# A change to a kernel

A Trainium2 kernel in raw Bass. Each change is traced through the code before it is run; then its result is given, and at the end why.

## The inputs

From the reference program:

~~~python
D_MODEL = 1024
BATCH = 1
SEQ = 1024
DEPTH = 2
DEC_BATCH = 8
DEC_SEQ = 1
PAST_LEN = 256
PAGE_SIZE = 128
N_EVEN = (DEPTH + 1) // 2
N_ODD = DEPTH // 2
MIX_WIDTH = D_MODEL
A_WIDTH = MIX_WIDTH // 2
A_GROUPS = 4
A_GROUP_DIM = A_WIDTH // A_GROUPS
A_CHUNK = 128
B_HEADS = 4
B_HEAD_DIM = (MIX_WIDTH // 2) // B_HEADS
B_WIDTH = B_HEADS * B_HEAD_DIM
B_CONV = 4
B_CHUNK = 64
C_HEADS = 8
C_HEAD_DIM = MIX_WIDTH // (2 * C_HEADS)
C_VDIM = 2 * C_HEAD_DIM
C_QBLOCK = 128
D_FF = ((8 * D_MODEL // 3 + 127) // 128) * 128
FFN_CONV = 3
EPS = 1e-6
EVEN_IN = 2 * A_WIDTH + 4 * B_WIDTH + 2 * B_HEADS
EVEN_SPLITS = [A_WIDTH, 2 * A_WIDTH, 2 * A_WIDTH + 3 * B_WIDTH, 2 * A_WIDTH + 4 * B_WIDTH, 2 * A_WIDTH + 4 * B_WIDTH + B_HEADS]
ODD_IN = 3 * MIX_WIDTH
kernel_name = "hybrid_gmlp_gdn_diffattn_step"
~~~

The reference program's inputs, by name, type and shape:

~~~text
x_prompt: float32 [1, 1024, 1024]
x_sample: float32 [8, 1, 1024]
cache_k: float32 [1, 20, 128, 8, 2, 64]
cache_v: float32 [1, 20, 128, 8, 128]
page_table: int32 [8, 2]
state_gdn: float32 [1, 8, 4, 128, 128]
state_gdn_conv: float32 [1, 8, 3, 1536]
state_ffn_conv: float32 [2, 8, 2, 2816]
norm_mix_pre: float32 [2, 1024]
norm_mix_post: float32 [2, 1024]
norm_ffn_pre: float32 [2, 1024]
norm_ffn_post: float32 [2, 1024]
w_in_even: float32 [1, 1024, 3080]
a_v_norm: float32 [1, 512]
a_w_s: float32 [1, 4, 128, 128]
a_b_s: float32 [1, 4, 128]
b_conv_w: float32 [1, 4, 1536]
b_a_log: float32 [1, 4]
b_dt_bias: float32 [1, 4]
b_out_norm: float32 [1, 128]
w_out_even: float32 [1, 1024, 1024]
w_in_odd: float32 [1, 1024, 3072]
c_lambda: float32 [1, 4, 64]
c_subln: float32 [1, 128]
w_out_odd: float32 [1, 1024, 1024]
w_ffn_gate: float32 [2, 1024, 2816]
w_ffn_up: float32 [2, 1024, 2816]
w_ffn_conv: float32 [2, 3, 2816]
b_ffn_conv: float32 [2, 2816]
w_ffn_down: float32 [2, 2816, 1024]
~~~

## The kernel

This version passes the check below. Parts that the changes do not touch are left out, as marked.

~~~python
import math
from contextlib import ExitStack
import numpy as np
import concourse.bass as bass
from concourse import mybir
ALU = mybir.AluOpType
ACT = mybir.ActivationFunctionType
F32 = mybir.dt.float32
F32R = mybir.dt.float32r
I32 = mybir.dt.int32
AX_X = mybir.AxisListType.X
P = 128
# ... lines 13 to 16 left out
TOK = PROMPT + SAMPLES
CH = TOK // 3
NCHUNK = PROMPT // P
FF = 2816
FT = FF // P
GROUPS = FT // 2
HEADS_B = 4
HEADS_C = 8
EPS = 1e-6
MASKED = -1e30
PAGES = 2
PAST = PAGES * P
LAM_INIT = 0.8 - 0.6 * math.exp(-0.3)
C_ID, C_INCL, C_STRICT, C_ONE = 0, 128, 256, 384
C_LEVEL = 512
C_SEL = C_LEVEL + 7 * 128
C_RESET = C_SEL + 8 * 128
C_DIST = C_RESET + PROMPT
C_SLOPE = C_DIST + PROMPT
C_SBIAS = C_SLOPE + HEADS_C
C_PAIR = C_SBIAS + PAST + 1
# ... lines 38 to 44 stand in the diff
    c[:, C_ID:C_ID + P] = np.eye(P)
    c[:, C_INCL:C_INCL + P] = i[:, None] <= i[None, :]
    c[:, C_STRICT:C_STRICT + P] = i[:, None] < i[None, :]
    c[:, C_ONE:C_ONE + P] = 1.0
# ... lines 49 to 54 stand in the diff
    dist = (np.arange(PROMPT) - (PROMPT - P))[None, :] - i[:, None]
    c[:, C_DIST:C_DIST + PROMPT] = np.where(dist <= 0, dist, MASKED)
    slopes = np.exp2(-8.0 * np.arange(1, HEADS_C + 1, dtype=np.float32) / HEADS_C).astype(np.float32)
    c[:, C_SLOPE:C_SLOPE + HEADS_C] = slopes
    head = (i // SAMPLES) % HEADS_C
# ... lines 60 to 64 left out
        first = C_HEAD + HEAD_COLS * h
        c[:, first], c[:, first + 1], c[:, first + 2] = slopes[h], -slopes[h], 64.0 ** -0.5 / slopes[h]
    return c
class Steps:
    def __init__(self, eng, sem, base=0):
        self.eng, self.sem, self.base, self.n = eng, sem, base, 0
# ... lines 71 to 92 left out
def ones_times(pe, T, r, src, first=True, last=True):
    for c in range(3):
        ins = pe.matmul(T.ps[:, 3 * r + c, 0:CH], T.con[:, C_ONE:C_ONE + P], src[:, c * CH:(c + 1) * CH],
                        start=first, stop=last)
# ... lines 97 to 102 left out
    def __init__(self, sem, T, bufs):
        self.T, self.bufs = T, bufs
        self.squared, self.summed = [sem("squared0"), sem("squared1")], [sem("summed0"), sem("summed1")]
# ... lines 106 to 112 left out
def stage_load_x(nc, T, x_prompt, x_sample, gains, consts):
    with ExitStack() as ctx:
        sb = lambda n, s, d=F32: ctx.enter_context(nc.sbuf_tensor("ld_" + n, s, d))
        sem = lambda n: nc.alloc_semaphore("ld_" + n)
        R = 4
        xin, xs, grow = sb("xin", [P, R, D]), sb("xs", [SAMPLES, D]), sb("grow", [8, D])
        const_in, small_in, landed = sem("const_in"), sem("small_in"), [sem(f"landed{r}") for r in range(R)]
        turned, moved = ([sem(f"{n}{r}") for r in range(R)] for n in ("turned", "moved"))
# ... lines 121 to 124 left out
            def _(sp):
                sp.dma_start(T.con[:], consts[:, 0:512]).then_inc(const_in, 16)
                with sp.Fori(0, NCHUNK // R) as i:
                    for r in range(R):
                        sp.wait_ge(turned[r], i)
                        sp.dma_start(xin[:, r, :], src[bass.ds(R * i + r, 1), :, :].rearrange("a p d -> p (a d)")
                                     ).then_inc(landed[r], 16)
                sp.dma_start(xs[:], x_sample.rearrange("b s d -> (b s) d")).then_inc(small_in, 16)
                for n, g in enumerate(gains):
                    sp.dma_start(grow[2 * n:2 * n + 2, :], g).then_inc(small_in, 16)
# ... lines 135 to 167 left out
    def __init__(self, nc, T, name, gain_row=None):
        sem = lambda n: nc.alloc_semaphore(name + n)
        self.T, self.gain_row, self.bufs = T, gain_row, None
        self.scaled, self.hi_done = sem("scaled"), sem("hi_done")
        self.lo_done = [sem("lo_done0"), sem("lo_done1")]
# ... lines 173 to 206 left out
        sb = lambda n, s, d=F32: ctx.enter_context(nc.sbuf_tensor(name + n, s, d))
        sem = lambda n: nc.alloc_semaphore(name + n)
# ... lines 209 to 251 left out
            def _(dve):
                steps = Steps(dve, dve_own)
                if post:
                    dve.wait_ge(root1, 1)
                    for k in range(KD):
                        steps.done(dve.tensor_tensor(T.acc[:, k, :], T.acc[:, k, :], rstd[:], ALU.mult))
                        dve.wait_ge(x_in[k % 4], 16 * (k // 4 + 1))
                        dve.scalar_tensor_tensor(out=T.acc[:, k, :], in0=T.acc[:, k, :],
                                                 scalar=T.gain[:, k, post_row:post_row + 1],
                                                 in1=xold[:, k % 4, :], op0=ALU.mult, op1=ALU.add).then_inc(x_new, 1)
            @block.gpsimd
            def _(pool):
                feed.first_gpsimd(pool)
            @block.tensor
            def _(pe):
                if post:
                    ones_times(pe, T, 0, T.sqsum[:]).then_inc(summed1, 1)
                for k in range(KD):
                    pe.wait_ge(squared, k + 1)
                    ones_times(pe, T, 1, sq[:, k % 2, :], k == 0, k == KD - 1).then_inc(summed2, 1)
class WeightFeed:
    SLOTS = 4
    def __init__(self, nc, T, name, matrices, column, buf, half):
        sem = lambda n: nc.alloc_semaphore(name + n)
        self.landed = [sem(f"landed{b}") for b in range(2)]
        self.hi, self.lo, self.made = ([sem(f"{n}{j}") for j in range(self.SLOTS)] for n in ("hi", "lo", "made"))
        self.raw = [T.wraw[:, 2048 * b:2048 * b + 2048].rearrange("p (k n) -> p k n", k=KD) for b in range(2)]
        self.slot_h, self.slot_l = ([t[:, 1024 * j:1024 * j + 1024].rearrange("p (k n) -> p k n", k=KD)
                                     for j in range(self.SLOTS)] for t in (T.wh, T.wl))
        self.w = [m.rearrange("(k p) m -> p k m", p=P) for m in matrices]
        self.column, self.buf, self.half = column, buf, half
        self.users = [[j for j in range(self.SLOTS) if buf(j) == b] for b in range(2)]
    def source(self, j):
        return self.raw[self.buf(j)][:, :, P * self.half(j):P * self.half(j) + P]
    def load(self, sp, i):
        for b in range(2):
            for j in self.users[b]:
                sp.wait_ge(self.lo[j], i)
            sp.dma_start(self.raw[b], self.w[b][:, :, bass.ds(self.column(b, i), 256)]).then_inc(self.landed[b], 16)
# ... lines 291 to 310 left out
    def __init__(self, nc, T, name, w):
        self.raw = [T.wraw[:, 1024 * r:1024 * r + 1024].rearrange("p (k n) -> p k n", k=KD) for r in range(4)]
        self.landed = [nc.alloc_semaphore(f"{name}landed{r}") for r in range(4)]
        self.w = w.rearrange("(k p) (m n) -> m p k n", p=P, n=P)
    def load(self, sp, m):
        sp.dma_start(self.raw[m % 4], self.w[m]).then_inc(self.landed[m % 4], 16)
    def first(self, sp):
        for m in range(4):
            self.load(sp, m)
class HeadWeights:
    def __init__(self, nc, T, w_in):
        self.raw = [T.wraw[:, 1024 * b:1024 * b + 1024].rearrange("p (k n) -> p k n", k=KD) for b in range(2)]
        self.landed = [nc.alloc_semaphore(f"at_w_landed{b}") for b in range(2)]
        self.w = w_in.rearrange("(k p) m -> p k m", p=P)
    def load_first(self, sp, b):
        sp.dma_start(self.raw[b], self.w[:, :, D * (1 + b):D * (1 + b) + P]).then_inc(self.landed[b], 16)
class QkvConv:
    TAPS, ROWS, KEEP = 4, 3 * SAMPLES + 4, 3 + SAMPLES
    FIRST, LAST = 2, 5
    BEFORE, AFTER = ACT.Gelu_apprx_tanh, ACT.Silu
    def __init__(self, w_conv, state, out_prompt, out_sample):
        self.w_conv, self.state, self.out_prompt, self.out_sample = w_conv, state, out_prompt, out_sample
def stage_project(nc, T, name, source, feed, m_tiles, out_scratch=None, tail=None, conv=None, summed=True):
# ... lines 334 to 336 left out
    PAD = 3
    with ExitStack() as ctx:
        sb = lambda n, s, d=F32: ctx.enter_context(nc.sbuf_tensor(name + n, s, d))
        sem = lambda n: nc.alloc_semaphore(name + n)
# ... lines 341 to 345 left out
        landed, hi, lo, made = feed.landed, feed.hi, feed.lo, feed.made
# ... lines 347 to 354 left out
        if conv is not None:
            M, ROWS, KEEP, TAPS = 3 * HEADS_B, conv.ROWS, conv.KEEP, conv.TAPS
# ... lines 357 to 570 left out
        sb = lambda n, s, d=F32: ctx.enter_context(nc.sbuf_tensor(name + n, s, d))
        sem = lambda n: nc.alloc_semaphore(name + n)
# ... lines 573 to 579 left out
        rows_in, turned, prm_done = sem("rows_in"), sem("turned"), sem("prm_done")
# ... lines 581 to 585 left out
        out_done, keep_turned, keep_moved = sem("out_done"), sem("keep_turned"), sem("keep_moved")
# ... lines 587 to 589 left out
        rows = ((slice(0, 2048), raw_d[0:ROWS, :]), (slice(2048, FF), sb("more_rows", [ROWS, FF - 2048])[:]))
# ... lines 591 to 594 left out
        cut = lambda t, k, c: t[:, k, CH * c:CH * c + CH]
# ... lines 596 to 811 left out
                def tile(t, g):
                    act.wait_ge(made[2 * t], g + 1)
                    act.wait_ge(kept, 2 * g + t)
                    act.wait_ge(conved, 2 * g + t)
                    act.activation(chunks(gate[:, 2:2 + TOK]), region(T.ps, 0), ACT.Copy).then_inc(gate_in, 1)
# ... lines 817 to 1496 left out
    T = Trunk()
    sb = lambda n, s, d=F32: ctx.enter_context(nc.sbuf_tensor(n, s, d))
    T.ps = ctx.enter_context(nc.psum_tensor("ps", [P, 8, 512], F32))
    T.wraw = sb("wraw", [P, 6144])
    T.con, T.eps = sb("con_sb", [P, 512]), sb("eps", [P, 1])
    T.ident = T.con[:, C_ID:C_ID + P]
    T.one = sb("one", [P, 1])
    T.gain = sb("gain", [P, KD, 8])
    T.acc = sb("acc", [P, KD, TOK])
    T.sqsum = sb("sqsum", [P, TOK])
    return T
class split_weights:
    def __init__(self, nc, T, name, columns):
        self.ctx, self.nc, self.T, self.name, self.columns = ExitStack(), nc, T, name, columns
    def __enter__(self):
        self.T.wh = self.ctx.enter_context(self.nc.sbuf_tensor(self.name + "wh", [P, self.columns], F32R))
        self.T.wl = self.ctx.enter_context(self.nc.sbuf_tensor(self.name + "wl", [P, self.columns], F32R))
# ... lines 1514 to 1516 left out
    def __init__(self, nc, T, name):
        self.ctx, self.nc, self.T, self.name = ExitStack(), nc, T, name
    def __enter__(self):
        self.T.hh = self.ctx.enter_context(self.nc.sbuf_tensor(self.name + "hi", [P, KD, TOK], F32R))
        self.T.hl = self.ctx.enter_context(self.nc.sbuf_tensor(self.name + "lo", [P, KD, TOK], F32R))
    def __exit__(self, *exc):
        return self.ctx.__exit__(*exc)
def over(ap, n):
    return ap.unsqueeze(1).to_broadcast([ap.shape[0], n, ap.shape[-1]])
def per_column(ap, w):
    return ap.unsqueeze(2).to_broadcast([ap.shape[0], ap.shape[1], w])
class TileFeed:
    SLOTS = 2
    def __init__(self, nc, T, name, w, tiles, column):
        sem = lambda n: nc.alloc_semaphore(name + n)
        self.landed, self.hi, self.lo = [sem("landed0"), sem("landed1")], sem("hi"), sem("lo")
        self.raw = [T.wraw[:, 1024 * b:1024 * b + 1024].rearrange("p (k n) -> p k n", k=KD) for b in range(2)]
        self.w, self.tiles, self.column = w.rearrange("(k p) m -> p k m", p=P), tiles, column
# ... lines 1535 to 1537 left out
    def load(self, sp, n):
        if n >= 2:
            sp.wait_ge(self.lo, n - 1)
        sp.dma_start(self.raw[n % 2], self.w[:, :, self.column(n):self.column(n) + P]).then_inc(self.landed[n % 2], 16)
# ... lines 1542 to 1555 left out
E_V, E_U, E_CONV, E_GATES, E_Z, E_TILES = 0, 4, 8, 20, 21, 25
def even_column(n):
    first = ((E_V, 4), (E_U, 0), (E_CONV, 8), (E_GATES, 24), (E_Z, 20))
# ... lines 1559 to 1565 stand in the diff
    with ExitStack() as ctx:
        sb = lambda n, s, d=F32: ctx.enter_context(nc.sbuf_tensor("ev_" + n, s, d))
        sem = lambda n: nc.alloc_semaphore("ev_" + n)
        pre, rstd1, col = sb("pre", [P, 2, PAD + TOK]), sb("rstd", [P, TOK]), sb("col", [P, 3])
# ... lines 1570 to 1601 left out
        turned, vt_moved, mixed_made, mix_moved, mix_own = (
# ... lines 1603 to 1610 left out
        bank = lambda n, c: T.ps[:, (3 * n + c) % 4, 0:CH]
        cut = lambda ap, c: ap[:, c * CH:(c + 1) * CH]
        loads = lambda n: n // 2 + 1 + (n % 2 == 0 and n >= E_GATES)
# ... lines 1614 to 1620 left out
        with nc.Block() as block:
            @block.sync
            def _(sp):
# ... lines 1624 to 1629 left out
                for n in range(2, E_TILES):
                    if n == E_GATES:
                        sp.wait_ge(t_zero, 1)
                        for j in range(2):
                            sp.dma_start(feed.raw[n % 2][:, :, 32 * j:32 * j + HEADS_B],
                                         feed.w[:, :, even_column(n) + HEADS_B * j:even_column(n) + HEADS_B * j + HEADS_B]
                                         ).then_inc(feed.landed[n % 2], 16)
                    else:
                        feed.load(sp, n)
                    if n == 2:
# ... lines 1640 to 1643 left out
                        sp.dma_start(gain, v_gain.rearrange("(g p) -> p g", p=P), allow_slow_non_contiguous=True
# ... lines 1645 to 1650 stand in the diff
                sp.wait_ge(n_scaled, 2 * HEADS_B)
                sp.dma_start(reset[:, 0:PROMPT], consts[:, C_RESET:C_RESET + PROMPT]).then_inc(reset_in, 16)
# ... lines 1653 to 1904 left out
            def _(pool):
                source.gpsimd(pool)
                for s in range(1, last_step + 1):
                    if s + 1 < E_TILES:
                        pool.wait_ge(unit_made, 3 * s)
                        feed.lo_half(pool, s + 1)
                        if s + 1 == E_GATES - 2:
                            pool.wait_ge(feed.lo, s + 2)
                            pool.memset(feed.raw[0], 0.0).then_inc(t_zero, 1)
                    if convolved(s - 1):
# ... lines 1915 to 1930 stand in the diff
        lt, kbe = (sb(n, [P, 3, H, P]) for n in "lt kbe".split())
        pt = sb("pt", [P, 4, H, P])
        lc, am = sb("lc", [P, H, B]), sb("am", [P, 2, SMALL, H, B])
        tc, ttc = sb("tc", [P, 3, H, B]), sb("ttc", [P, 3, H, B])
        p1, p5 = sb("p1", [P, H, B]), sb("p5", [P, H, B])
        ta, p6 = sb("ta", [P, H, 2 * B]), sb("p6", [P, H, 2 * B])
        bank = [T.ps[:, n, :].rearrange("p (h n) -> p h n", h=H) for n in range(8)]
        small = [T.ps[:, n, 0:H * B].rearrange("p (h n) -> p h n", h=H) for n in range(8)]
        wide = T.ps[:, 6, 0:H * 2 * B].rearrange("p (h n) -> p h n", h=H)
        cols = lambda c: slice(P * c, P * c + P)
        Q = lambda c, h: qkv[:, h, cols(c)]
# ... lines 1942 to 1948 stand in the diff
        lc_done, masked, qe_done, scaled, k_taken, v_taken = (
            sem(n) for n in "lc_done masked qe_done scaled k_taken v_taken".split())
        p1_made, p1_moved, merged, updated, turned = (sem(n) for n in "p1_made p1_moved merged updated turned".split())
        p5_made, p5_moved, r5_made, r5_moved = (sem(n) for n in "p5_made p5_moved r5_made r5_moved".split())
# ... lines 1953 to 1975 stand in the diff
                def spread_gates(c):
# ... lines 1977 to 1981 left out
                        pe.wait_ge(s_updated, c - 3)
# ... lines 1983 to 1989 stand in the diff
                    pe.transpose(T.ps[:, 2, 0:64], gates[:, cols(c)], T.ident[0:64, 0:64]).then_inc(spread, 1)
# ... lines 1991 to 2001 left out
                def turn_keys(c):
                    pe.wait_ge(lt_done, c + 1)
                    for h in heads:
                        ins = pe.transpose(bank[3][:, h, :], K(c, h), T.ident)
                    ins.then_inc(k_turned, 1)
                def turn_values(c):
                    pe.wait_ge(pt_done, c + 1)
                    for h in heads:
                        ins = pe.transpose(bank[2][:, h, :], V(c, h), T.ident)
                    ins.then_inc(v_turned, 1)
                def off_block(c, l):
                    pe.wait_ge(updated, SMALL * c + l)
                    pe.wait_ge(masked, c + 1)
                    for h in heads:
                        for j in range(NB):
                            ins = pe.matmul(small[4][rows(j), h, :], am[rows(j), c % 2, l, h, :], tc[rows(j), c % 3, h, :],
                                            start=True, stop=True, tile_position=(B * j, B * j))
                    ins.then_inc(p1_made, 1)
                def merge(c, l):
                    pe.wait_ge(p1_moved, (SMALL - 1) * c + l)
                    pe.wait_ge(turned, SMALL * c + l)
                    for h in heads:
                        for j in range(NB):
                            ins = pe.matmul(small[5][rows(j), h, :], ttc[rows(j), c % 3, h, :], p1[rows(j), h, :],
                                            start=True, stop=True, tile_position=(B * j, B * j))
                    ins.then_inc(merged, 1)
                def off_32(c):
                    pe.wait_ge(updated, SMALL * c + SMALL)
                    if c:
                        pe.wait_ge(tt_done, c)
                    for h in heads:
                        for j in (0, 2):
                            ins = pe.matmul(small[6][rows(j + 1), h, :], lt[rows(j), c % 3, h, rows(j + 1)],
                                            tc[rows(j), c % 3, h, :], start=True, stop=True, tile_position=(B * j, B * j + B))
                    ins.then_inc(p5_made, 1)
                def merge_32(c):
                    pe.wait_ge(p5_moved, c + 1)
                    pe.wait_ge(turned, SMALL * c + SMALL)
                    for h in heads:
                        for j in (0, 2):
                            pe.matmul(small[6][rows(j), h, :], p5[rows(j + 1), h, :], ttc[rows(j + 1), c % 3, h, :],
                                      start=True, stop=True, tile_position=(B * j + B, B * j))
                        ins = pe.matmul(small[6][rows(1), h, :], ttc[rows(1), c % 3, h, :], p5[rows(1), h, :],
# ... lines 2045 to 2066 left out
                def solve(c):
                    x = c % 2
                    pe.wait_ge(w2_moved, c + 1)
# ... lines 2070 to 2075 stand in the diff
                    ins.then_inc(u_made, 1)
                def outer(c):
# ... lines 2078 to 2083 left out
                def output(c, hs):
# ... lines 2085 to 2087 left out
                        pe.wait_ge(decayed, 5 * (c + 4))
                    for h in hs:
# ... lines 2090 to 2138 stand in the diff
                        turn_values(f)
            @block.vector
            def _(dve):
                def differences(c):
                    x = c % 2
                    dve.wait_ge(spread, c + 1)
                    dve.tensor_copy(col[:, c % 3, :], T.ps[:, 2, 0:64]).then_inc(col_copied, 1)
# ... lines 2146 to 2151 left out
                def scores(c):
                    x = c % 2
                    dve.wait_ge(decayed, 5 * c + 2)
                    dve.tensor_tensor(beg[:, c % 3, :], col[:, c % 3, 0:H], eg_col[:, c % 3, :], ALU.mult).then_inc(beg_done, 1)
                    dve.tensor_tensor(lt[:, c % 3], dm[:, x], bank[1], ALU.mult).then_inc(beta_used, 1)
                def key_scores(c):
                    dve.wait_ge(beta_used, c + 1)
                    dve.wait_ge(kk_made, c + 1)
                    dve.tensor_tensor(lt[:, c % 3], lt[:, c % 3], bank[3], ALU.mult).then_inc(lt_done, 1)
                def query_scores(c):
                    dve.wait_ge(kq_made, c + 1)
                    dve.tensor_tensor(pt[:, c % 4], dm[:, c % 2], bank[2], ALU.mult).then_inc(pt_done, 1)
                def first(c):
                    dve.wait_ge(masked, c + 1)
                    dve.tensor_tensor(ttc[:, c % 3], over(ident[:], H), am[:, c % 2, 0], ALU.subtract).then_inc(turned, 1)
                    dve.wait_ge(turned, SMALL * c + 1)
                    dve.transpose(tc[:, c % 3].rearrange("p h n -> p (h n)"), ttc[:, c % 3].rearrange("p h n -> p (h n)")
                                  ).then_inc(updated, 1)
                def update(c, l):
                    dve.wait_ge(merged, (SMALL - 1) * c + l)
                    dve.wait_ge(updated, SMALL * c + l)
                    dve.tensor_tensor(tc[:, c % 3], tc[:, c % 3], small[5], ALU.subtract).then_inc(updated, 1)
                    dve.wait_ge(updated, SMALL * c + l + 1)
                    dve.transpose(ttc[:, c % 3].rearrange("p h n -> p (h n)"), tc[:, c % 3].rearrange("p h n -> p (h n)")
# ... lines 2176 to 2181 stand in the diff
                    for j in range(2):
                        dve.tensor_copy(ta[rows(j), :, rows(j)], tc[rows(j), c % 3])
                def take_32(c):
# ... lines 2185 to 2188 left out
                    dve.tensor_scalar(ta[rows(1), :, rows(0)], small[6][rows(1)], -1.0, None, ALU.mult).then_inc(r5_moved, 1)
                def take_64(c):
                    dve.wait_ge(r6_made, c + 1)
                    dve.tensor_scalar(tt[rows(0, 2), c % 2, :, rows(2, 2)], wide[rows(0, 2)], -1.0, None, ALU.mult
                                      ).then_inc(tt_done, 1)
                def take_u(c):
                    dve.wait_ge(u_made, c + 1)
                    dve.tensor_copy(u[:, c % 2], bank[7]).then_inc(u_moved, 1)
                def new_state(c):
# ... lines 2198 to 2200 left out
                    for h in heads:
                        ins = dve.scalar_tensor_tensor(out=state[:, 1 - x, h, :], in0=state[:, x, h, :],
                                                       scalar=eg_end[:, c, h:h + 1], in1=bank[1][:, h, :],
# ... lines 2204 to 2238 stand in the diff
                    x = c % 2
                    act.wait_ge(diffed, c + 1)
                    act.activation(eg_col[:, c % 3, :], col[:, c % 3, 32:32 + H], ACT.Exp).then_inc(decayed, 1)
# ... lines 2242 to 2244 left out
                    act.activation(eg[:, x], bank[0], ACT.Exp).then_inc(decayed, 1)
                    act.activation(eg_end[:, c, :], bank[0][:, :, P - 1], ACT.Exp).then_inc(decayed, 1)
                    act.activation(wend[:, c % 3, :], wend[:, c % 3, :], ACT.Exp).then_inc(decayed, 1)
                def compact(c):
                    act.wait_ge(lt_done, c + 1)
                    if c:
                        act.wait_ge(masked, c)
                    for j in range(NB):
                        ins = act.activation(lc[rows(j)], lt[rows(j), c % 3, :, rows(j)], ACT.Copy)
                    ins.then_inc(lc_done, 1)
# ... lines 2255 to 2262 left out
                def move_p1(c, l):
                    act.wait_ge(p1_made, (SMALL - 1) * c + l)
                    act.activation(p1[:], small[4], ACT.Copy).then_inc(p1_moved, 1)
# ... lines 2266 to 2270 left out
                def move_p6(c):
                    act.wait_ge(p6_made, c + 1)
                    act.activation(p6[rows(2, 2)], wide[rows(2, 2)], ACT.Copy).then_inc(p6_moved, 1)
                def move_w2(c):
                    act.wait_ge(w2_made, c + 1)
                    act.activation(w2[:, c % 2], bank[7], ACT.Copy, scale=-1.0).then_inc(w2_moved, 1)
                def take_output(c):
                    act.wait_ge(o_made, 2 * c + 2)
                    act.activation(qkv[:, 0:H, cols(c)], bank[0], ACT.Copy).then_inc(o_moved, 1)
                for r in range(-3, NCHUNK):
# ... lines 2281 to 2301 stand in the diff
                        take_keys(f)
                    if has_z:
                        move_w2(z)
                    if has_f:
                        take_values(f)
            @block.gpsimd
            def _(pool):
                def mask(c):
# ... lines 2310 to 2313 left out
                    level = masks[:].unsqueeze(2).to_broadcast([P, SMALL, H, B])
                    pool.tensor_tensor(am[:, c % 2], lower, level, ALU.mult).then_inc(masked, 1)
                def scale(c):
# ... lines 2317 to 2324 left out
                    pool.tensor_tensor(qkv[:, 2 * H:3 * H, cols(c)], qkv[:, 2 * H:3 * H, cols(c)],
                                       per_column(col[:, c % 3, 0:H], P), ALU.mult).then_inc(scaled, 1)
                def queries(c):
# ... lines 2328 to 2333 stand in the diff
                        queries(f - 1)
# ... lines 2335 to 2337 left out
            def _(sp):
                sp.wait_ge(s_updated, NCHUNK)
                sp.dma_start(state_out.rearrange("h d e -> d h e"), state[:, NCHUNK % 2]).then_inc(out_done, 16)
                sp.wait_ge(out_done, 16)
def stage_sample_and_gate(nc, T, qkv, gates, consts, state_in, state_out, g_out, first_weights):
    H, B = HEADS_B, SAMPLES
    J = H * B
    with ExitStack() as ctx:
        sb = lambda n, s, d=F32: ctx.enter_context(nc.sbuf_tensor("gs_" + n, s, d))
        sem = lambda n: nc.alloc_semaphore("gs_" + n)
        sel, st, kq = sb("sel", [64, 8, P]), sb("st", [P, J, P]), sb("kq", [P, J, 2])
# ... lines 2349 to 2352 left out
        con_in, gain_in, staged, spread = sem("con_in"), sem("gain_in"), sem("staged"), sem("spread")
        st_in = [sem(f"st_in{h}") for h in range(H)]
        a_done, sums_made, steps_s, u_done = sem("a_done"), sem("sums_made"), sem("steps"), sem("u_done")
        turned, ud_done, outer, st_new, out_done = sem("turned"), sem("ud_done"), sem("outer"), sem("st_new"), sem("out_done")
# ... lines 2357 to 2361 left out
        HALF = PROMPT // 2
        sums = lambda h, c: T.ps[:, 4 + 2 * (h % 2) + c, :]
        with nc.Block() as block:
# ... lines 2365 to 2440 left out
            def _(dve):
# ... lines 2442 to 2484 left out
                for half in range(2):
                    cols = slice(16 * half, 16 * half + 16)
# ... lines 2487 to 2499 left out
def mixer_even(nc, T, x_t, ins, outs, consts, first_weights):
# ... lines 2501 to 2506 stand in the diff
                feed.slots(nc, slots, "in0")
                stage_norm(nc, T, "nm0", None, x_t, feed)
# ... lines 2509 to 2517 stand in the diff
    def __init__(self, nc, ctx, cache_k, q_rows):
        sb = lambda n, s, d=F32: ctx.enter_context(nc.sbuf_tensor("sr_" + n, s, d))
        self.xs, self.table = sb("xs", [P, 3 * HEADS_C, SAMPLES]), sb("table", [1, SAMPLES * PAGES], I32)
        self.sc = sb("sc", [P, PAGES, SAMPLES, 2 * HEADS_C])
        self.cache_k, self.q_rows, self.pages = cache_k, q_rows, cache_k.shape[0]
    def buffers(self, nc, ctx):
        sb = lambda n, s, d=F32: ctx.enter_context(nc.sbuf_tensor("sr_" + n, s, d))
        self.page, self.query = sb("page", [P, D]), sb("query", [P, D])
        self.page_in, self.query_in, self.multiplied, self.reduced, self.page_free = (
            nc.alloc_semaphore("sr_" + n) for n in ("page_in", "query_in", "multiplied", "reduced", "page_free"))
    def page_row(self, sp, cache, dst, n, signal):
        row = sp.value_load(self.table[0:1, bass.ds(n, 1)], min_val=0, max_val=self.pages - 1)
# ... lines 2530 to 2549 left out
def stage_heads(nc, T, weights, samples, consts, nlam, subln_cols, subln_rows, c_lambda, c_subln, page_table, k_out, v_out):
    H, NQ = HEADS_C, NCHUNK
    spans = [(i + 1) * P for i in range(NQ)]
    parts = [1 if s <= 512 else 2 for s in spans]
    LEAD, UNITS, HALF = 3, 6, PROMPT // 2
# ... lines 2555 to 2570 left out
        sb = lambda n, s, d=F32: ctx.enter_context(nc.sbuf_tensor("at_" + n, s, d))
        sem = lambda n: nc.alloc_semaphore("at_" + n)
# ... lines 2573 to 2610 left out
        scores = lambda c, i: T.ps[:, first_bank(c, i):first_bank(c, i) + parts[i], 0:spans[i] // parts[i]]
# ... lines 2612 to 3026 left out
def stage_attention_sample(nc, T, samples, consts, nlam, subln_cols, cache_v, k_out, v_out, first_weights):
    H, B = HEADS_C, SAMPLES
# ... lines 3029 to 3031 left out
        sb = lambda n, s, d=F32: ctx.enter_context(nc.sbuf_tensor("as_" + n, s, d))
        sem = lambda n: nc.alloc_semaphore("as_" + n)
        R = 4
        page, scp = sb("page", [P, R, PAGES, D]), sb("scp", [P, PAGES, P])
        sbias, half, pair = sb("sbias", [P, PAST + 1]), sb("half", [P, 2]), sb("pair", [P, J])
# ... lines 3037 to 3041 left out
        con_in, own, t_made, s_moved, exped, p_turned, wc_done, wn_made = (
            sem(n) for n in "con_in own t_made s_moved exped p_turned wc_done wn_made".split())
# ... lines 3044 to 3122 left out
            def _(act):
                steps = Steps(act, act_own)
                act.preload_act_table_set(ROOT_TABLES)
                act.wait_ge(s_moved, 1)
                act.activation(s[:], s[:], ACT.Exp, bias=mx[:, 1:2], accum_out=sm[:, 0:1]).then_inc(exped, 1)
                act.wait_ge(rows_turned, 1)
                act.activation(kv_rows[:], kv_flat, ACT.Copy).then_inc(rows_moved, 1)
                act.wait_ge(ss_made, 1)
                rsqrt_of(act, steps, rs[:], T.ps[:, 0, 0:J], 1.0 / P, T.eps[:]).then_inc(rooted, 1)
# ... lines 3132 to 3170 left out
        cols = ctx.enter_context(nc.sbuf_tensor("subln_cols", [P, 1], F32))
        rows = ctx.enter_context(nc.sbuf_tensor("subln_rows", [P, P], F32))
# ... lines 3173 to 3185 left out
        T = open_trunk(nc, ctx)
# ... lines 3187 to 3221 left out
    arrays, ins, outs = {}, {}, {}
# ... lines 3223 to 3225 left out
        ins[name] = nc.dram_tensor(f"in_{name}", a.shape, mybir.dt.from_np(a.dtype), kind="ExternalInput").ap()
    arrays["in_constants"] = shape_constants()
    consts = nc.dram_tensor("in_constants", [P, C_END], F32, kind="ExternalInput").ap()
    for name, shape in _OUTS:
        outs[name] = nc.dram_tensor(f"out_{name}", shape, F32, kind="ExternalOutput").ap()
# ... lines 3231 to 3233 left out
~~~

## The check

Each version is built for the chip and then run in the instruction-level simulator with its race detector on. The run must end, and the outputs must be finite and agree with the reference within bounds. A version can fail by a data race, a semaphore race, a deadlock, NaN or inf, wrong values, a read of memory that it has not written, or a refusal by the build. The simulator fills memory that was never written with NaN and refuses most reads of bytes that still belong to an earlier tile.

## Change 1, to the kernel above

~~~diff
--- before.py
+++ after.py
@@ -38,7 +38,9 @@
 C_HALF = C_PAIR + 64
 C_HEAD = C_HALF + 2
 HEAD_COLS = 3
-C_END = C_HEAD + HEAD_COLS * HEADS_C
+C_BLOCK = C_HEAD + HEAD_COLS * HEADS_C
+LEVELS, BLOCK = 5, 32
+C_END = C_BLOCK + (LEVELS + 1) * BLOCK
 def shape_constants():
     c = np.zeros((P, C_END), np.float32)
     i = np.arange(P)
@@ -49,6 +51,10 @@
     for n, s in enumerate((1, 2, 4, 8, 16, 32, 64)):
         col, row = i[:, None] // s, i[None, :] // s
         c[:, C_LEVEL + n * P:C_LEVEL + (n + 1) * P] = (row % 2 == 1) & (col == row - 1)
+        if n < LEVELS:
+            block = ((row % 2 == 1) & (col == row - 1))[:BLOCK, :BLOCK]
+            c[:, C_BLOCK + n * BLOCK:C_BLOCK + (n + 1) * BLOCK] = np.tile(block, (P // BLOCK, 1))
+    c[:, C_BLOCK + LEVELS * BLOCK:C_BLOCK + (LEVELS + 1) * BLOCK] = np.tile(np.eye(BLOCK), (P // BLOCK, 1))
     for n in range(8):
         c[n if n < 4 else 32 + n - 4, C_SEL + n * P:C_SEL + (n + 1) * P] = 1.0
     c[:, C_RESET:C_RESET + PROMPT] = np.arange(PROMPT) % P != 0
@@ -1559,7 +1565,7 @@
     start, tile = [f for f in first if f[0] <= n][-1]
     return P * (tile + n - start)
 def stage_even(nc, T, source, feed, qkv, gates, w_conv, conv_state, conv_prompt, conv_sample, v_gain, w_s, b_s, chunk_v,
-               a_log, dt_bias, consts):
+               a_log, dt_bias, consts, ready):
     G, M, TAPS, PAD = 4, 3 * HEADS_B, 4, 3
     ROWS, KEEP = 3 * SAMPLES + 4, 3 + SAMPLES
     last_step = E_TILES
@@ -1645,6 +1651,8 @@
                                      ).then_inc(par_in, 16)
                         sp.dma_start(col[hr, 0:1], a_log.rearrange("(a b) -> a b", b=1)).then_inc(col_in, 16)
                         sp.dma_start(col[hr, 1:2], dt_bias.rearrange("(a b) -> a b", b=1)).then_inc(col_in, 16)
+                    if n == 12:
+                        ready.load(sp)
                     if n == 14:
                         sp.wait_ge(cv_moved, 1)
                         sp.dma_start(chunk_v, cv).then_inc(cv_out, 16)
@@ -1915,16 +1923,28 @@
                         m = s - 1 - E_CONV
                         pool.wait_ge(dve_took, 3 * m + 3)
                         pool.tensor_copy(last[:, m, :], pre[:, (s - 1) % 2, PROMPT:PAD + TOK]).then_inc(kept, 1)
-def stage_delta(nc, T, qkv, gates, consts, state_out):
+class DeltaConstants:
+    def __init__(self, nc, T, consts):
+        self.landed, self.loads, self.consts = nc.alloc_semaphore("gd_const_in"), 3, consts
+        self.block = T.sqsum[:, 512:512 + (LEVELS + 1) * BLOCK]
+        self.masks = self.block[:, 0:LEVELS * BLOCK].rearrange("p (l n) -> p l n", l=LEVELS)
+        self.ident = self.block[:, LEVELS * BLOCK:]
+        self.sel = T.wraw[0:64, 5632:6144].rearrange("p (h n) -> p h n", h=HEADS_B)
+    def load(self, sp):
+        sp.dma_start(self.block, self.consts[:, C_BLOCK:C_END]).then_inc(self.landed, 16)
+        for half in range(2):
+            sp.dma_start(self.sel[32 * half:32 * half + 32],
+                         self.consts[32 * half:32 * half + 32, C_SEL + 512 * half:C_SEL + 512 * half + 512]
+                         .rearrange("p (h n) -> p h n", h=HEADS_B)).then_inc(self.landed, 16)
+def stage_delta(nc, T, qkv, gates, ready, state_out):
     H = HEADS_B
-    B = 32
-    SMALL = 5
+    B, SMALL = BLOCK, LEVELS
     NB = P // B
     heads = range(H)
     with ExitStack() as ctx:
         sb = lambda n, s, d=F32: ctx.enter_context(nc.sbuf_tensor("gd_" + n, s, d))
         sem = lambda n: nc.alloc_semaphore("gd_" + n)
-        masks, sel, cap, ident = sb("masks", [P, SMALL, B]), sb("sel", [64, 8, P]), sb("cap", [P, P]), sb("ident", [P, B])
+        masks, sel, ident, cap = ready.masks, ready.sel, ready.ident, sb("cap", [P, P])
         col, eg_col, beg, wend = (sb(n, [P, 3, w]) for n, w in (("col", 64), ("eg_col", H), ("beg", H), ("wend", H)))
         eg_end = sb("eg_end", [P, NCHUNK, H])
         eg, dm, tt, w2, u, state = (sb(n, [P, 2, H, P]) for n in "eg dm tt w2 u state".split())
@@ -1942,7 +1962,7 @@
         K = lambda c, h: qkv[:, H + h, cols(c)]
         V = lambda c, h: qkv[:, 2 * H + h, cols(c)]
         rows = lambda j, n=1: slice(B * j, B * (j + n))
-        con_in, con_done, out_done = sem("con_in"), sem("con_done"), sem("out_done")
+        cap_done, cleared, out_done = sem("cap_done"), sem("cleared"), sem("out_done")
         spread, k_turned, v_turned = sem("spread"), sem("k_turned"), sem("v_turned")
         col_copied, diffed, decayed, beg_done = sem("col_copied"), sem("diffed"), sem("decayed"), sem("beg_done")
         kk_made, kq_made, beta_used, lt_done, pt_done = (sem(n) for n in "kk_made kq_made beta_used lt_done pt_done".split())
@@ -1953,23 +1973,6 @@
         p6_made, p6_moved, r6_made, tt_done = (sem(n) for n in "p6_made p6_moved r6_made tt_done".split())
         w2_made, w2_moved, u_made, u_moved, o_made, o_moved, s_made, s_updated = (
             sem(n) for n in "w2_made w2_moved u_made u_moved o_made o_moved s_made s_updated".split())
-        with nc.Block() as block:
-            @block.sync
-            def _(sp):
-                for j in range(NB):
-                    level = consts[rows(j), C_LEVEL:C_LEVEL + SMALL * P].rearrange("p (l n) -> p l n", l=SMALL)
-                    sp.dma_start(masks[rows(j)], level[:, :, rows(j)]).then_inc(con_in, 16)
-                    sp.dma_start(ident[rows(j)], consts[rows(j), C_ID + B * j:C_ID + B * j + B]).then_inc(con_in, 16)
-                sp.dma_start(sel[:], consts[0:64, C_SEL:C_SEL + 8 * P].rearrange("p (l n) -> p l n", l=8)
-                             ).then_inc(con_in, 16)
-            @block.vector
-            def _(dve):
-                dve.memset(state[:, 0], 0.0)
-                dve.memset(tt[:], 0.0)
-                dve.memset(ta[:], 0.0)
-                dve.tensor_scalar(cap[:], T.con[:, C_INCL:C_INCL + P], -MASKED, MASKED, ALU.mult, ALU.add
-                                  ).then_inc(con_done, 1)
-                dve.wait_ge(con_in, 16 * (2 * NB + 1))
         with nc.Block() as block:
             @block.tensor
             def _(pe):
@@ -1983,7 +1986,7 @@
                     for h in heads:
                         for half in range(2):
                             r = slice(32 * half, 32 * half + 32)
-                            pe.matmul(bank[1 - half][:, h, :], sel[r, H * half + h, :], gates[r, cols(c)],
+                            pe.matmul(bank[1 - half][:, h, :], sel[r, h, :], gates[r, cols(c)],
                                       start=True, stop=True)
                     if c:
                         pe.wait_ge(v_taken, c)
@@ -2070,6 +2073,8 @@
                     pe.wait_ge(scaled, 3 * c + 3)
                     if c:
                         pe.wait_ge(s_updated, c)
+                    else:
+                        pe.wait_ge(cleared, 2)
                     for h in heads:
                         pe.matmul(bank[7][:, h, :], tt[:, x, h, :], V(c, h), start=True, stop=False)
                         ins = pe.matmul(bank[7][:, h, :], w2[:, x, h, :], state[:, x, h, :], start=False, stop=True)
@@ -2090,49 +2095,48 @@
                         pe.matmul(bank[0][:, h, :], state[:, x, h, :], Q(c, h), start=True, stop=False)
                         ins = pe.matmul(bank[0][:, h, :], u[:, x, h, :], pt[:, c % 4, h, :], start=False, stop=True)
                     ins.then_inc(o_made, 1)
+                pe.wait_ge(ready.landed, 16 * ready.loads)
                 for r in range(-3, NCHUNK):
                     z, y, f = r + 1, r + 2, r + 3
                     has_r, has_z, has_y, has_f = (0 <= c < NCHUNK for c in (r, z, y, f))
                     if has_f:
                         spread_gates(f)
                     if has_y:
-                        off_block(y, 1)
+                        off_block(y, 2)
                     if has_z:
                         off_32(z)
                     if has_r:
                         solve(r)
                     if has_y:
-                        merge(y, 1)
+                        merge(y, 2)
                     if has_f:
                         key_key(f)
                     if has_z:
                         merge_32(z)
                     if has_y:
-                        off_block(y, 2)
+                        off_block(y, 3)
                     if has_r:
                         outer(r)
                     if has_y:
-                        merge(y, 2)
+                        merge(y, 3)
                     if has_z:
                         off_64(z)
                     if has_f:
                         key_query(f)
                     if has_y:
-                        off_block(y, 3)
+                        off_block(y, 4)
                     if has_r:
                         output(r, heads[0:2])
                     if has_y:
-                        merge(y, 3)
+                        merge(y, 4)
                     if has_z:
                         merge_64(z)
                     if has_r:
                         output(r, heads[2:4])
-                    if has_y:
-                        off_block(y, 4)
                     if has_f:
+                        off_block(f, 1)
                         turn_keys(f)
-                    if has_y:
-                        merge(y, 4)
+                        merge(f, 1)
                     if has_z:
                         keys(z)
                     if has_f:
@@ -2176,6 +2180,8 @@
                                   ).then_inc(turned, 1)
                 def place(c):
                     x = c % 2
+                    if c == 0:
+                        dve.wait_ge(cleared, 1)
                     dve.wait_ge(turned, SMALL * c + SMALL)
                     for j in range(NB):
                         dve.tensor_copy(tt[rows(j), x, :, rows(j)], ttc[rows(j), c % 3])
@@ -2204,35 +2210,38 @@
                                                        op0=ALU.mult, op1=ALU.add)
                     ins.then_inc(s_updated, 1)
                     dve.wait_ge(s_updated, c + 1)
+                dve.tensor_scalar(cap[:], T.con[:, C_INCL:C_INCL + P], -MASKED, MASKED, ALU.mult, ALU.add
+                                  ).then_inc(cap_done, 1)
+                dve.wait_ge(cap_done, 1)
+                dve.wait_ge(ready.landed, 16 * ready.loads)
                 for r in range(-3, NCHUNK):
                     z, y, f = r + 1, r + 2, r + 3
                     has_r, has_z, has_y, has_f = (0 <= c < NCHUNK for c in (r, z, y, f))
                     if has_f:
                         differences(f)
+                        scores(f)
                     if has_r:
                         take_u(r)
                     if has_y:
-                        update(y, 1)
+                        update(y, 2)
                     if has_f:
-                        scores(f)
+                        key_scores(f)
                     if has_z:
                         take_32(z)
                     if has_r:
                         new_state(r)
                     if has_y:
-                        update(y, 2)
+                        update(y, 3)
                     if has_f:
-                        key_scores(f)
                         query_scores(f)
-                    if has_y:
-                        update(y, 3)
-                    if has_z:
-                        take_64(z)
+                        first(f)
                     if has_y:
                         update(y, 4)
                         place(y)
+                    if has_z:
+                        take_64(z)
                     if has_f:
-                        first(f)
+                        update(f, 1)
             @block.scalar
             def _(act):
                 def decay(c):
@@ -2281,21 +2290,21 @@
                     z, y, f = r + 1, r + 2, r + 3
                     has_r, has_z, has_y, has_f = (0 <= c < NCHUNK for c in (r, z, y, f))
                     if has_y:
-                        move_p1(y, 1)
+                        move_p1(y, 2)
                     if has_z:
                         move_p5(z)
                     if has_f:
                         decay(f)
                     if has_y:
-                        move_p1(y, 2)
+                        move_p1(y, 3)
+                    if has_f:
+                        compact(f)
                     if has_z:
                         move_p6(z)
                     if has_y:
-                        move_p1(y, 3)
+                        move_p1(y, 4)
                     if has_f:
-                        compact(f)
-                    if has_y:
-                        move_p1(y, 4)
+                        move_p1(f, 1)
                     if has_r:
                         take_output(r)
                     if has_f:
@@ -2328,6 +2337,10 @@
                     pool.wait_ge(kq_made, c + 1)
                     pool.tensor_tensor(qkv[:, 0:H, cols(c)], qkv[:, 0:H, cols(c)], eg[:, c % 2], ALU.mult
                                        ).then_inc(qe_done, 1)
+                pool.memset(tt[:], 0.0)
+                pool.memset(ta[:], 0.0).then_inc(cleared, 1)
+                pool.memset(state[:, 0], 0.0).then_inc(cleared, 1)
+                pool.wait_ge(ready.landed, 16 * ready.loads)
                 for f in range(NCHUNK + 1):
                     if f:
                         scale(f - 1)
@@ -2501,6 +2514,7 @@
     with ExitStack() as ctx:
         qkv = ctx.enter_context(nc.sbuf_tensor("qkv", [P, 3 * HEADS_B, TOK], F32))
         gates = ctx.enter_context(nc.sbuf_tensor("gates", [64, TOK], F32))
+        ready = DeltaConstants(nc, T, consts)
         with nc.cleanup_on_exit():
             with split_pair(nc, T, "mix_in0"), ExitStack() as slots:
                 feed = TileFeed(nc, T, "in0", ins["w_in_even"][0], E_TILES, even_column)
@@ -2509,9 +2523,9 @@
                 stage_even(nc, T, StageInput(nc, T, "h0", 0), feed, qkv, gates, ins["b_conv_w"][0], ins["state_gdn_conv"][0],
                            outs["gdn_conv_prompt"][0], outs["gdn_conv_sample"][0], ins["a_v_norm"][0], ins["a_w_s"][0],
                            ins["a_b_s"][0], outs["chunk_v"][0].rearrange("b s c -> (b s) c"), ins["b_a_log"][0],
-                           ins["b_dt_bias"][0], consts)
+                           ins["b_dt_bias"][0], consts, ready)
         with nc.cleanup_on_exit():
-            stage_delta(nc, T, qkv, gates, consts, outs["gdn_state_prompt"][0, 0])
+            stage_delta(nc, T, qkv, gates, ready, outs["gdn_state_prompt"][0, 0])
             stage_sample_and_gate(nc, T, qkv, gates, consts, ins["state_gdn"][0], outs["gdn_state_sample"][0],
                                   ins["b_out_norm"][0], first_weights)
 class SampleRows:
~~~

### Trace

**Step 1. The hunks in order.**
- Constants: `C_BLOCK`, `LEVELS, BLOCK = 5, 32`; `C_END` grows by 192 columns.
- `shape_constants`: five 32-wide level masks and a 32-wide identity, tiled over four partition blocks.
- `stage_even`: new argument `ready`; at `n == 12` SP issues `ready.load(sp)`.
- `DeltaConstants`: views `T.sqsum[:, 512:704]` and `T.wraw[0:64, 5632:6144]`, semaphore `gd_const_in`, three DMAs.
- `stage_delta`: `masks, sel, ident` come from `ready`; semaphores `cap_done`, `cleared`; the set-up Block is removed.
- PE: `sel[r, h, :]`; `solve` waits on `cleared`; a wait on `ready.landed`; levels reordered, level 1 moved to chunk f.
- DVE: `place` waits on `cleared`; `cap` made in the main block; reordered `scores`, `key_scores`, `first`, `take_64`, `update`.
- ACT: `move_p1` and `compact` reordered.
- Pool: memsets of `tt`, `ta`, `state[:, 0]`, and a wait on `ready.landed`.
- `mixer_even`: builds `ready` and passes it to both stages.

**Step 2. Are the new constants the same values?** The old mask block for partitions 32j to 32j+31 took the diagonal 32 by 32 part of each level. For s = 1 to 16, 32j/s is even, so parity and neighbour relation do not depend on j. `np.tile(block, (P // BLOCK, 1))` gives the same rows. The identity is `np.eye(32)` tiled, as the old `ident` was. The widths are 5·32 + 32 = 192, and `sqsum` columns 512:704 are 192 wide. Equal.

**Step 3. Does `sel` keep its meaning?** Selector n has its ones on row n for n < 4, else on row 32 + n − 4. Half 1 loads rows 32:64 from `C_SEL + 512`, which is n = 4 to 7, into h = 0 to 3. The reader `sel[r, h, :]` with `r` = rows 32:64 finds selector 4 + h. Half 0 likewise.

**Step 4. Who writes and who reads the `ready` bytes?** Three DMAs add 16 each, and PE, DVE and Pool wait for 48 before their loops, the full count that the Trainium skill's DMA page requires. ACT reads none of the three views in its printed lines. In `stage_even`, `TileFeed.raw` ends at `wraw` column 2048, and the printed Pool memset covers only `feed.raw[0]`. Whether an unprinted line of `stage_even` uses `sqsum` or the tail of `wraw` cannot be seen. `ready` is made before the first `cleanup_on_exit`; what that clears is not printed.

**Step 5. Do the moved memsets precede their readers?** Pool writes `tt`, then `ta` with `cleared` = 1, then `state[:, 0]` with `cleared` = 2. Each Q7 core takes its instructions in turn, so the completion of `ta` covers `tt`. `place(0)` waits for 1 before its first write of `tt` and `ta`. `solve(0)` waits for 2 before reading `state`; `output(0)` follows it on PE. The printed accesses are covered.

**Step 6. `cap`.** DVE writes it, increments `cap_done` and waits for 1 before its loop. No printed line of another engine names `cap`; the lines inside `differences` are left out.

**Step 7. Do the level counts on PE and ACT still fit?** `move_p1(c, l)` waits for `p1_made` ≥ 4c + l. At r = −3, f = 0: `off_block(0, 1)` gives 1. At r = −2, y = 0: levels 2, 3, 4 give 2, 3, 4, then `off_block(1, 1)` gives 5 = 4·1 + 1. The order remains chunk by chunk. `merge` uses the same order, and ACT's `move_p1(y, 2..4)`, then `move_p1(f, 1)`, matches it.

**Step 8. Does DVE keep the same order for `updated` and `turned`?** Both counts assume 5 per chunk: `first(c)` increments each once, and each of the four `update(c, l)` calls does so again (`updated` on the subtract, `turned` on the transpose, whose increment is visible as the context `).then_inc(turned, 1)` ahead of `place`). `place` confirms it with `dve.wait_ge(turned, SMALL * c + SMALL)`.

The new DVE order in one trip has, in this order and among other calls, `update(y, 2)`, `key_scores(f)`, `update(y, 3)`, `query_scores(f)`, `first(f)`, `update(y, 4)`, `place(y)`, `take_64(z)`, `update(f, 1)`. So `first(f)` precedes the last update of y = f − 1. On PE and ACT the chunks did not interleave; here they do.

**Step 9. First trip, r = −3: f = 0, no y.** `first(0)`: the subtract makes `turned` 1; `dve.wait_ge(turned, SMALL * c + 1)` asks for 1 and passes; `updated` becomes 1. PE's `off_block(0, 1)` needs `updated` ≥ 1, and `merge(0, 1)` needs `p1_moved` ≥ 1 and `turned` ≥ 1. `update(0, 1)` gets `merged` = 1; `updated` and `turned` become 2.

**Step 10. Second trip, r = −2: f = 1, y = 0.** `update(0, 2)` leaves both counts at 3. `update(0, 3)` leaves both at 4. Then `first(1)`: after `masked` ≥ 2 its subtract makes `turned` 5. Its next line asks for `turned` ≥ 5·1 + 1 = 6. The missing increment belongs to `update(0, 4)`, which stands after `first(1)` on the same queue. VectorE is strict FIFO, so that instruction cannot pass the wait.

Could another engine add to `turned`? The printed PE uses only wait on it: `merge(c, l)` at 5c + l, `merge_32` at 5c + 5. An additional increment elsewhere would break the count of five per chunk that `first` and `place` held in the earlier order, where `first(c)` came after all of chunk c − 1 and met 5c + 1 exactly. DVE therefore stays at this wait.

**Step 11. What follows the stop.** PE may issue `merge(0, 4)`, since `updated` = 4 and `turned` ≥ 4, and then `off_block(1, 1)` waits for `updated` ≥ 6, which only DVE can supply. ACT stops at `move_p1(1, 1)`, for want of `p1_made` = 5. The whole stage stands still. Nothing on this path depends on timing.

**Step 12. Weighing.** The unseen uses of `sqsum` and the `wraw` tail could hide a race, but nothing printed shows one. The wait in `first(1)` is certain on every schedule: `turned` reaches 5 and 6 is asked for, with the sixth increment behind the wait. The forecast is a deadlock in the second trip of `stage_delta`.

Verdict before the run: it deadlocks (chance of passing: 3 in 100).

### Result

The version deadlocked.

~~~text
DeadlockException: Deadlock detected!
simulate(): machine quiescent with 18 timeline(s) still parked — deadlock:
  core 0 I-3467: parked on SemWait { wait: SyncWait { sync_type: semaphore, id: 129, ant_name: Some("gd_updated"), wait_mode: sem_ge_imm, wait_value: Some(6), wait_reg: None }, receive_overhead_ns: 12 }
  core 0 I-5292: parked on SemWait { wait: SyncWait { sync_type: semaphore, id: 130, ant_name: Some("gd_turned"), wait_mode: sem_ge_imm, wait_value: Some(6), wait_reg: None }, receive_overhead_ns: 7 }
  core 0 I-5773: parked on SemWait { wait: SyncWait { sync_type: semaphore, id: 126, ant_name: Some("gd_p1_made"), wait_mode: sem_ge_imm, wait_value: Some(5), wait_reg: None }, receive_overhead_ns: 8 }
[cut]
~~~

## Trying a fix

Step 10 found this stop: `gd_turned` ≥ 6 is the wait in `first(1)`; by step 11 `gd_updated` ≥ 6 and `gd_p1_made` ≥ 5 follow. The printed message is cut. `first(f)` must follow `update(y, 4)`; no other printed DVE call breaks chunk order.

~~~diff
--- before.py
+++ after.py
@@ -2235,5 +2235,4 @@
                     if has_f:
                         query_scores(f)
-                        first(f)
                     if has_y:
                         update(y, 4)
@@ -2242,4 +2241,5 @@
                         take_64(z)
                     if has_f:
+                        first(f)
                         update(f, 1)
             @block.scalar
~~~

With `first(f)` after `update(y, 4)`, its subtract makes `turned` 5f + 1, so its wait passes. PE issues `merge(y, 4)` and `merge_64(z)` before `off_block(f, 1)`, so no printed cycle remains; `merge(f, 1)` also waits until `small[5]` has been read. The remaining risk is a race that the deadlock hid, for example in the later trips of the moved `scores(f)`. A pass is more likely. Chance of passing: 83 in 100.

The patched version passed the check.

The run confirms that no deadlock and no detected race is left; it was not run on a chip. The patch cures the fault and keeps level 1 in chunk f's trip. It gives up issuing `first(f)` ahead of `update(y, 4)`, and holds `first(f)` behind `place(y)` and `take_64(z)` too. Separate counts for the two increments in `first`, with every wait on `turned` and `updated` renumbered, would be another place to mend. It would also need a wait in `merge(f, 1)` for the subtract of `update(y, 4)`, since the separate count of `first(f)` would no longer show that `small[5]` has been read.

## Why change 1 failed

The deciding rule is the code's own arithmetic together with strict FIFO order on VectorE, which the Trainium skill's TensorE page states: a wait cannot be met by an increment that stands behind it on the same queue.

The kernel before the change was protected because `first(f)` stood last in the trip, after `update(y, 4)`, so both counts rose chunk by chunk.

A chip would hang as well by that rule (not run).

The trace in hindsight. The forecast was right, and by the real cause: step 10 decided it and step 11 named the two followers. Step 5's claim that "the completion of `ta` covers `tt`" rests on each Q7 core taking its instructions in turn; the patched version leaves `place` waiting for `cleared` at 1, and it passes, which agrees with the claim in the simulator. Step 4's unseen uses of `sqsum` and the `wraw` tail, and step 6's left-out lines, could not be judged from the printed lines. The patched version changes none of those buffers and passes, which suggests that there is no fault there.

To carry over. When a step is moved across another that shares its counting semaphore on one in-order queue, recompute every wait in the new issue order; a wait whose missing increment stands later on the same queue never ends.
